# Hybrid encoder layer: gated linear attention, differential attention, bidirectional SSD, final norm

A Trainium2 kernel in Tile, and a series of changes to it. Each change is traced through the code, then its result is given.

The kernel normalizes 16 meta tokens and 512 sequence tokens, transposes them into 16 feature tiles `uh` with low parts `ul`, and runs three mixers (SSD, gated linear attention, differential attention) before the output projection, the residual and the final norm. Most projection weights stream through the two-deep `wpool` on `nc.sync` and are split into two float32r parts, so that most projections are sums of three products in PSUM. Working tiles share the tags "ya", "o", "st", "ev" and "w" in `wk`, and PSUM tiles share `pm` and `pb` with four slots each. The framework records every access to a tile and generates the semaphore waits between engines and transfers; a tile takes a slot of its tag at its first write and gives it up after its last reader.

## The inputs

The reference program's inputs, by name, type and shape:

~~~text
x: float32 [1, 512, 2048]
meta_tokens: float32 [16, 2048]
rel_bias: float32 [32, 4]
final_norm_w: float32 [2048]
norm_w: float32 [1, 2048]
w_in: float32 [1, 2048, 6208]
w_out: float32 [1, 2048, 2048]
gla_wa2: float32 [1, 2, 16, 256]
gla_ba: float32 [1, 2, 256]
gla_norm_w: float32 [1, 128]
diff_lambda: float32 [1, 4, 64]
diff_norm_w: float32 [1, 128]
conv_w: float32 [1, 5, 1536]
conv_b: float32 [1, 1536]
ssd_A_log: float32 [1, 2, 16]
ssd_dt_bias: float32 [1, 2, 16]
ssd_D: float32 [1, 16]
ssd_norm_w: float32 [1, 1024]
~~~

## The kernel

This version passes the check below.

~~~python
from contextlib import ExitStack
import math
import concourse.bass as bass
import concourse.tile as tile
from concourse import mybir
from concourse._compat import with_exitstack
F32 = mybir.dt.float32
F32R = mybir.dt.float32r
U32 = mybir.dt.uint32
AF = mybir.ActivationFunctionType
ALU = mybir.AluOpType
AX = mybir.AxisListType
PSUM = bass.MemoryType.PSUM
DRAM = bass.MemoryType.DRAM
P = 128
NM = 16
S = 512
L = NM + S
HA = NM + 2 * P
HB = L - HA
HL = L // 2
D = 2048
KT = D // P
EPS = 1e-6
NC = 4
C_GQ, C_GK, C_GV, C_GG, C_CODE = 0, 256, 512, 1024, 1536
C_DQ, C_DK, C_DV, C_DG = 1568, 2080, 2592, 3104
C_Z, C_X, C_B, C_C, C_DT = 3616, 4640, 5664, 5920, 6176
NTAB = 1040
LAMBDA_INIT = 0.8 - 0.6 * math.exp(-0.3 * 0)
M_ID, M_LE, M_GE, M_ONE, M_DU, M_GT, M_LT, M_LEC, M_GEC = range(9)
def mm(nc, out, lhsT, rhs, start=True, stop=True):
    nc.tensor.matmul(out, lhsT=lhsT, rhs=rhs, start=start, stop=stop)
@with_exitstack
def encoder_kernel(ctx, tc, x, meta, rel_bias, final_norm_w, norm_w, w_in, w_out, gla_wa2, gla_ba,
                   gla_norm_w, diff_lambda, diff_norm_w, conv_w, conv_b, A_log, dt_bias, ssd_D,
                   ssd_norm_w, masks, umask, onehot, pick, out):
    nc = tc.nc
    ctx.enter_context(nc.allow_low_precision(reason="operands split exactly into two float32r parts"))
    ctx.enter_context(nc.allow_non_contiguous_dma(reason="small parameter rows"))
    const = ctx.enter_context(tc.tile_pool(name="const", bufs=1))
    upool = ctx.enter_context(tc.tile_pool(name="upool", bufs=1))
    wpool = ctx.enter_context(tc.tile_pool(name="wpool", bufs=2))
    wk = ctx.enter_context(tc.tile_pool(name="wk", bufs=1))
    small = ctx.enter_context(tc.tile_pool(name="small", bufs=4))
    dram = ctx.enter_context(tc.tile_pool(name="dram", bufs=1, space=DRAM))
    ps_m = ctx.enter_context(tc.tile_pool(name="ps_m", bufs=4, space=PSUM))
    ps_b = ctx.enter_context(tc.tile_pool(name="ps_b", bufs=4, space=PSUM))
    def pm():
        return ps_m.tile([P, 512], F32, name="pm", tag="pm")
    def pb():
        return ps_b.tile([P, 512], F32, name="pb", tag="pb")
    BUFS = {"ya": 12, "o": 8, "st": 12, "ev": 4, "w": 8}
    def slot(tag, shape=None, dt=F32, name=None):
        return wk.tile(shape or [P, 532], dt, name=name or tag, tag=tag, bufs=BUFS[tag])
    def cpy(out, in_, **kw):
        nc.scalar.activation(out, in_, AF.Copy, **kw)
    tt = nc.vector.tensor_tensor
    ts_ = nc.vector.tensor_scalar
    stt = nc.vector.scalar_tensor_tensor
    gtt = nc.gpsimd.tensor_tensor
    xv = x.rearrange("b (t p) d -> (b t) p d", p=P)
    xt = {}
    def load_x(t):
        for j in range(4):
            xt[t, j] = slot("ya" if t < 2 else "o", [P, 512], name="xt")
            nc.sync.dma_start(xt[t, j], xv[t][:, j * 512:(j + 1) * 512])
    warm = const.tile([P, 1], F32, name="warm")
    nc.vector.memset(warm, 0.0)
    nc.scalar.activation(warm, warm, AF.Exp)
    for i in range(2):
        mt = wpool.tile([P, 1024], F32, name="mt", tag="whi" if i else "wlo")
        nc.sync.dma_start(mt[0:NM], meta[:, i * 1024:(i + 1) * 1024])
        for j in range(2):
            xt[4, 2 * i + j] = mt[:, j * 512:(j + 1) * 512]
    load_x(0)
    mtile = const.tile([P, 5, P], F32, name="masks")
    nc.sync.dma_start(mtile[:, M_ID], masks[M_ID])
    ident = mtile[:, M_ID, :]
    load_x(1)
    vecs = slot("st", [92, P], name="vecs")
    nc.sync.dma_start(vecs[0:16], norm_w.rearrange("o (k p) -> (o k) p", p=P))
    nc.sync.dma_start(vecs[16:76], conv_w.rearrange("o k (j p) -> (o k j) p", p=P))
    nc.sync.dma_start(vecs[76:88], conv_b.rearrange("o (j p) -> (o j) p", p=P))
    nc.sync.dma_start(vecs[88:92].rearrange("h (z k) -> h z k", z=2),
                        gla_ba.rearrange("o z (h k) -> (o h) z k", h=4))
    mhalf = const.tile([P, 8], F32, name="mhalf")
    nc.gpsimd.memset(mhalf, -0.5)
    def rstd(ss, n, cols, rows=P):
        v = small.tile([P, 8], F32, name="rs_v", tag="rs_v")
        r = small.tile([P, 8], F32, name="rs_r", tag="rs_r")
        ts_(v[0:rows, 0:cols], ss, 1.0 / n, EPS, ALU.mult, ALU.add)
        gtt(r[0:rows, 0:cols], v[0:rows, 0:cols], mhalf[0:rows, 0:cols], ALU.pow)
        return r
    def wtile(shape, dt, name, tag):
        if tag is None:
            return wpool.tile(shape, dt, name=name, tag=name)
        return slot(tag, shape, dt, name=name)
    def wsplit(parts, shape, raw_tag=None, tag=None):
        raw = wtile(shape, F32, "wraw", raw_tag)
        for dst, src in parts(raw):
            nc.sync.dma_start(dst, src)
        hi = wtile(shape, F32R, "whi", tag)
        lo = wtile(shape, F32R, "wlo", tag)
        with tc.high_priority():
            cpy(hi, raw)
            tt(lo, raw, hi.bitcast(F32), ALU.subtract)
        return hi, lo
    win = w_in.rearrange("o (k p) c -> p (o k) c", p=P)
    wout = w_out.rearrange("o (k p) c -> p (o k) c", p=P)
    def t1_weights(c0, nk, tag):
        out_ = []
        for k0 in range(0, KT, 8):
            raw = wpool.tile([P, 8, P], F32, name="wraw")
            nc.sync.dma_start(raw, win[:, k0:k0 + 8, c0:c0 + P])
            for i in range(0, 8, nk):
                hi = slot(tag, [P, nk, P], F32R, name="whi")
                lo = slot(tag, [P, nk, P], F32R, name="wlo")
                cpy(hi, raw[:, i:i + nk])
                tt(lo, raw[:, i:i + nk], hi.bitcast(F32), ALU.subtract)
                out_.append((hi, lo))
        return out_
    def t1_half(acc, ws, hf):
        nk = KT // len(ws)
        o, us = (acc[0][:, 0:HA], slice(0, HA)) if hf == 0 else (acc[1][:, 0:HB], slice(HA, L))
        for k in range(KT):
            hi, lo = ws[k // nk]
            for n, (wt, ur) in enumerate(((hi, uh[k]), (hi, ul[k]), (lo, uh[k]))):
                mm(nc, o, wt[:, k % nk, :], ur[:, us], k == 0 and n == 0, k == KT - 1 and n == 2)
    def t1(cols, tokens=True):
        acc = (pm(), pm()) if tokens else (pm(),)
        for kc in range(2):
            ks = slice(kc * 8, kc * 8 + 8)
            c0 = cols[0][0]
            hi, lo = wsplit(lambda raw: [(raw, win[:, ks, c0:c0 + P])], [P, 8, P])
            for kk in range(8):
                k = kc * 8 + kk
                for n, (wt, ur) in enumerate(((hi, uh[k]), (hi, ul[k]), (lo, uh[k]))):
                    first = k == 0 and n == 0
                    last = k == KT - 1 and n == 2
                    if tokens:
                        mm(nc, acc[0][:, 0:HA], wt[:, kk, :], ur[:, 0:HA], first, last)
                        mm(nc, acc[1][:, 0:HB], wt[:, kk, :], ur[:, HA:L], first, last)
                    else:
                        mm(nc, acc[0], wt[:, kk, :], ur[:, NM:L], first, last)
        return acc if tokens else acc[0]
    def take(dst, acc, rows=slice(0, P), **kw):
        cpy(dst[rows, 0:HA], acc[0][rows, 0:HA], **kw)
        cpy(dst[rows, HA:L], acc[1][rows, 0:HB], **kw)
    def t2(src, c0, ah, al, off, order=tuple(range(KT)), nk=2):
        acc = [pm() for _ in range(NC)]
        for n in range(0, KT, nk):
            k0 = order[n]
            hi, lo = wsplit(lambda raw: [(raw, src[:, k0:k0 + nk, c0:c0 + 512])], [P, nk, 512])
            for t in range(NC):
                ts = slice(off + t * P, off + (t + 1) * P)
                for kk in range(nk):
                    k = k0 + kk
                    first = n == 0 and kk == 0
                    last = n == KT - nk and kk == nk - 1
                    mm(nc, acc[t], ah[k][:, ts], hi[:, kk, :], first, False)
                    mm(nc, acc[t], ah[k][:, ts], lo[:, kk, :], False, False)
                    mm(nc, acc[t], al[k][:, ts], hi[:, kk, :], False, last)
        return acc
    def v4(ap):
        return ap.rearrange("p (a b) -> p a b", a=4)
    uh = [upool.tile([P, L], F32R, name=f"uh{k}", tag=f"uh{k}") for k in range(KT)]
    ul = [upool.tile([P, L], F32R, name=f"ul{k}", tag=f"ul{k}") for k in range(KT)]
    b_w = t1_weights(C_B, 4, "st")
    comb_w = []
    for k0 in (0, 8):
        raw = slot("ev", [P, 8, 64], name="wraw")
        for i, c0 in enumerate((C_CODE, C_DT)):
            nc.sync.dma_start(raw[:, :, 32 * i:32 * i + 32], win[:, k0:k0 + 8, c0:c0 + 32])
        w_ = wpool.tile([P, 8, P], F32R, name="whi")
        cpy(w_[:, :, 0:64], raw)
        tt(w_[:, :, 64:P], raw, w_[:, :, 0:64].bitcast(F32), ALU.subtract)
        comb_w.append(w_)
    load_x(2)
    load_x(3)
    def comb_half(acc, hf):
        o, us = (acc[0][:, 0:HA], slice(0, HA)) if hf == 0 else (acc[1][:, 0:HB], slice(HA, L))
        for k in range(KT):
            for n, ur in enumerate((uh[k], ul[k])):
                mm(nc, o, comb_w[k // 8][:, k % 8, :], ur[:, us], k == 0 and n == 0, k == KT - 1 and n == 1)
    vt = const.tile([P, 92], F32, name="vt")
    pv = pb()
    nc.tensor.transpose(pv[:, 0:92], vecs, ident[0:92, 0:92])
    nc.vector.tensor_copy(vt, pv[:, 0:92])
    nw = vt[:, 0:16]
    gba = vt[:, 88:92]
    def normalize(t):
        rows = NM if t == 4 else P
        ss = small.tile([P, 1], F32, name="ss")
        ssq = small.tile([P, 5], F32, name="ssq", bufs=5)
        nc.gpsimd.memset(ssq[:, 4:5], EPS)
        for j in range(4):
            scr = slot("w")
            if j < (2 if t < 2 else 3):
                nc.scalar.activation(scr[0:rows, 0:512], xt[t, j][0:rows], AF.Square, scale=D ** -0.5,
                                     accum_out=ssq[0:rows, j:j + 1])
            else:
                nc.vector.tensor_tensor_reduce(scr[0:rows, 0:512], xt[t, j][0:rows], xt[t, j][0:rows], 1.0 / D, 0.0,
                                               ALU.mult, ALU.add, ssq[0:rows, j:j + 1])
        nc.vector.tensor_reduce(ss[0:rows], ssq[0:rows], AX.X, ALU.add)
        r = small.tile([P, 1], F32, name="r")
        gtt(r[0:rows], ss[0:rows], mhalf[0:rows, 0:1], ALU.pow)
        for j in range(4):
            if j == 3:
                cpy(xt[t, j][0:rows], xt[t, j][0:rows], scale=r[0:rows, 0:1])
            else:
                ts_(xt[t, j][0:rows], xt[t, j][0:rows], r[0:rows, 0:1], None, ALU.mult)
    def features(parts, us):
        for k in range(KT):
            pt = pb()
            n = 0
            for t in parts:
                rows = NM if t == 4 else P
                nc.tensor.transpose(pt[:, n:n + rows], xt[t, k // 4][0:rows, (k % 4) * P:(k % 4 + 1) * P],
                                    ident[0:rows, 0:rows])
                n += rows
            cpy(uh[k][:, us], pt[:, 0:n], scale=nw[:, k:k + 1])
            stt(ul[k][:, us], pt[:, 0:n], nw[:, k:k + 1], uh[k][:, us].bitcast(F32), ALU.mult, ALU.subtract)
    for t in (4, 0, 1):
        normalize(t)
    features((4, 0, 1), slice(0, HA))
    comb_ps, b_ps = (pm(), pm()), (pm(), pm())
    t1_half(b_ps, b_w, 0)
    comb_half(comb_ps, 0)
    for t in (2, 3):
        normalize(t)
    features((2, 3), slice(HA, L))
    t1_half(b_ps, b_w, 1)
    comb_half(comb_ps, 1)
    ut = const.tile([P, P], U32, name="umask")
    nc.sync.dma_start(ut, umask)
    row32 = const.tile([P, 80], F32, name="row32")
    nc.sync.dma_start(row32[:, 0:32], dt_bias.rearrange("o z h -> o (z h)").broadcast_to([P, 32]))
    nc.sync.dma_start(row32[:, 32:64], A_log.rearrange("o z h -> o (z h)").broadcast_to([P, 32]))
    nc.sync.dma_start(row32[:, 64:80], ssd_D.broadcast_to([P, 16]))
    gn = const.tile([P, 2, P], F32, name="gn")
    nc.sync.dma_start(gn[:, 0], gla_norm_w.broadcast_to([P, P]))
    nc.sync.dma_start(gn[:, 1], diff_norm_w.broadcast_to([P, P]))
    ts_(gn[:, 0], gn[:, 0], 0.5, None, ALU.mult)
    ts_(gn[:, 1], gn[:, 1], 1.0 - LAMBDA_INIT, 0.5, ALU.mult, ALU.mult)
    nc.sync.dma_start(mtile[:, 1:5], masks[1:5].rearrange("m p q -> p m q"))
    mstr = slot("w", [P, 4, P], name="mstr")
    nc.sync.dma_start(mstr, masks[5:9].rearrange("m p q -> p m q"))
    pks = slot("w", [P, 32], name="pks")
    nc.sync.dma_start(pks, pick.rearrange("p z h -> p (z h)"))
    pkr = const.tile([P, 32], F32R, name="pkr")
    cpy(pkr, pks)
    cwx = const.tile([P, 5, 8], F32, name="cwx")
    cwb = const.tile([P, 5, 4], F32, name="cwb")
    cvv = vt[:, 16:76].rearrange("p (k j) -> p k j", j=12)
    cbb = const.tile([P, 12], F32, name="cbb")
    ts_(cwx, cvv[:, :, 0:8], 0.25, None, ALU.mult)
    ts_(cwb, cvv[:, :, 8:12], 0.5, None, ALU.mult)
    ts_(cbb[:, 0:8], vt[:, 76:84], 0.25, None, ALU.mult)
    ts_(cbb[:, 8:12], vt[:, 84:88], 0.5, None, ALU.mult)
    comb = const.tile([P, L], F32, name="comb")
    for acc, us, n in ((comb_ps[0], slice(0, HA), HA), (comb_ps[1], slice(HA, L), HB)):
        cpy(comb[0:64, us], acc[64:P, 0:n])
        tt(comb[0:64, us], acc[0:64, 0:n], comb[0:64, us], ALU.add)
    ptd = pb()
    for c in range(NC):
        nc.tensor.transpose(ptd[:, c * P:c * P + 64], comb[0:64, NM + c * P:NM + (c + 1) * P], ident[0:64, 0:64])
    ptm = pb()
    nc.tensor.transpose(ptm[0:NM, 0:64], comb[0:64, 0:NM], ident[0:64, 0:64])
    dts = slot("w", [P, 3, 5, 32], name="dts")
    dtx, sp_e, sp_u = dts[:, 0], dts[:, 1], dts[:, 2]
    nc.gpsimd.memset(dtx, 0.0)
    tt(dtx[:, 0:4], v4(ptd)[:, :, 32:64], row32[:, None, 0:32].broadcast_to([P, 4, 32]), ALU.add)
    tt(dtx[0:NM, 4], ptm[0:NM, 32:64], row32[0:NM, 0:32], ALU.add)
    sp_l = slot("w", [P, 5, 32], name="sp_l")
    dtt = const.tile([P, 5, 32], F32, name="dtt")
    nc.scalar.activation(sp_e, dtx, AF.Abs)
    nc.scalar.activation(sp_e, sp_e, AF.Exp, scale=-1.0)
    ts_(sp_u, sp_e, 1.0, None, ALU.add)
    nc.scalar.activation(sp_l, sp_u, AF.Ln)
    stt(sp_e, sp_u, -1.0, sp_e, ALU.add, ALU.subtract)
    nc.scalar.activation(sp_u, sp_l, AF.Exp, scale=-1.0)
    tt(sp_e, sp_e, sp_u, ALU.mult)
    tt(sp_l, sp_l, sp_e, ALU.subtract)
    stt(dtt, dtx, 0.0, sp_l, ALU.max, ALU.add)
    ea = const.tile([P, 32], F32, name="ea")
    nc.scalar.activation(ea, row32[:, 32:64], AF.Exp)
    at = const.tile([P, 5, 32], F32, name="at")
    stt(at, dtt, -1.0, ea[:, None, :].broadcast_to([P, 5, 32]), ALU.mult, ALU.mult)
    pd = pb()
    for j, (m, z) in enumerate(((M_GT, 0), (M_LE, 0), (M_LT, 1), (M_GE, 1), (M_ONE, 0), (M_ONE, 1))):
        mm(nc, pd[:, j * 64:(j + 1) * 64], mstr[:, m - M_GT] if m >= M_GT else mtile[:, m, :],
           at[:, 0:4, z * 16:z * 16 + 16])
    mm(nc, pd[0:NM, 384:400], mstr[0:NM, 0, 0:NM], at[0:NM, 4, 0:16])
    dec = const.tile([P, 6, 4, 16], F32, name="dec")
    nc.scalar.activation(dec.rearrange("p a b c -> p (a b c)"), pd[:, 0:384], AF.Exp)
    Xs = const.tile([P, 2, 4, 16], F32, name="Xs")
    px = pb()
    for z in range(2):
        mm(nc, px[:, z * 64:(z + 1) * 64], mstr[:, 2 + z], at[:, 0:4, z * 16:z * 16 + 16])
    ts_(Xs[:, 0].rearrange("p c h -> p (c h)"), px[:, 0:64], -1.0, None, ALU.mult)
    nc.vector.tensor_copy(Xs[:, 1].rearrange("p c h -> p (c h)"), px[:, 64:128])
    Xr = slot("w", [P, S], F32R, name="Xr")
    for z in range(2):
        px = pb()
        for c in range(NC):
            mm(nc, px[0:32, c * P:(c + 1) * P], at[:, c, :], mstr[:, 2 + z])
        zs = slice(32 * z, 32 * z + 32)
        cpy(Xr[zs], px[0:32])
        tt(Xr[64 + 32 * z:96 + 32 * z], px[0:32], Xr[zs].bitcast(F32), ALU.subtract)
    xem = const.tile([NM, 16], F32, name="xem")
    nc.scalar.activation(xem, pd[0:NM, 384:400], AF.Exp)
    tt(xem, xem, dtt[0:NM, 4, 0:16], ALU.mult)
    xef = const.tile([P, 2, 4, 16], F32, name="xef")
    tt(xef[:, 0], dtt[:, 0:4, 0:16], dec[:, 0], ALU.mult)
    tt(xef[:, 1], dtt[:, 0:4, 16:32], dec[:, 2], ALU.mult)
    dtd = const.tile([P, 4, 16], F32, name="dtd")
    tt(dtd, dtt[:, 0:4, 0:16], dtt[:, 0:4, 16:32], ALU.subtract)
    def conv_tile(j, tag, cps=None):
        if cps is None:
            cps = t1([(C_X + j * P, P, 0)])
        xp = slot("ev", name="xp")
        nc.gpsimd.memset(xp[:, 0:2], 0.0)
        nc.gpsimd.memset(xp[:, 530:532], 0.0)
        take(xp[:, 2:530], cps)
        cw = cwx[:, :, j] if j < 8 else cwb[:, :, j - 8]
        acc = slot(tag, [P, L], name="acc")
        ts_(acc, xp[:, 0:L], cw[:, 0:1], cbb[:, j:j + 1], ALU.mult, ALU.add)
        for k in range(1, 5):
            stt(acc, xp[:, k:k + L], cw[:, k:k + 1], acc, ALU.mult, ALU.add)
        th = slot("ev", [P, L], name="th")
        nc.scalar.activation(th, acc, AF.Tanh, scale=2.0 if j < 8 else 1.0)
        stt(acc, th, 1.0, acc, ALU.add, ALU.mult)
        return acc
    def hb(ap):
        return ap[:, :, None].broadcast_to([ap.shape[0], ap.shape[1], 64])
    def h3(ap):
        return ap.rearrange("p (h d) -> p h d", d=64)
    def bc(ap):
        return ap[:, :, None].broadcast_to([P, 4, P])
    scd = const.tile([P, 2, NC], F32, name="scd")
    dfac = const.tile([P, NC, 16], F32, name="dfac")
    yacc = {}
    def ssd_decay(g):
        em = []
        for h in range(g * 8, g * 8 + 8):
            dtm = slot("w", [P, 4, P], name="dtm")
            gtt(dtm, mtile[:, None, M_LE, :].broadcast_to([P, 4, P]), bc(dtd[:, :, h]), ALU.mult)
            gtt(dtm, dtm, bc(dtt[:, 0:4, 16 + h]), ALU.add)
            sg = slot("w", [P, 4, P], name="sg")
            for z in range(2):
                px = pb()
                mm(nc, px, pkr[:, z * 16 + h:z * 16 + h + 1].broadcast_to([P, P]), Xr)
                for c in range(NC):
                    if z == 0:
                        nc.scalar.activation(sg[:, c], px[:, c * P:(c + 1) * P], AF.Identity, bias=Xs[:, 0, c, h:h + 1])
                    else:
                        stt(sg[:, c], px[:, c * P:(c + 1) * P], Xs[:, 1, c, h:h + 1], sg[:, c], ALU.subtract, ALU.min)
            m = slot("ya", [P, 4, P], name="m")
            nc.scalar.activation(m, sg, AF.Exp)
            tt(m, m, dtm, ALU.mult)
            em.append(m)
        return em
    def halves(src, hi, lo):
        cpy(hi, src)
        tt(lo, src, hi.bitcast(F32), ALU.subtract)
    def mm3(out, a, b):
        mm(nc, out, a[0], b[0], True, False)
        mm(nc, out, a[0], b[1], False, False)
        mm(nc, out, a[1], b[0], False, True)
    def ssd_group(g, em):
        BT = conv_tile(8 + g, "st", b_ps if g == 0 else None)
        CT = conv_tile(10 + g, "st")
        xfs = [conv_tile(4 * g + j, "o") for j in range(4)]
        G8 = slice(g * 8, g * 8 + 8)
        G8b = slice(16 + g * 8, 24 + g * 8)
        def cs(c):
            return slice(0, NM) if c == 4 else slice(NM + c * P, NM + (c + 1) * P)
        Bt = [slot("st", [P, 4, P], F32R, name="Bt") for _ in range(2)]
        pt = pb()
        for c in range(NC):
            nc.tensor.transpose(pt[:, c * P:(c + 1) * P], BT[:, cs(c)], ident)
        halves(v4(pt), *Bt)
        CTs = [slot("st", [P, L], F32R, name="CTs") for _ in range(2)]
        halves(CT, *CTs)
        Btm = small.tile([NM, P], F32, name="Btm", bufs=2)
        pt = pb()
        nc.tensor.transpose(pt[0:NM, 0:P], BT[:, 0:NM], ident)
        nc.vector.tensor_copy(Btm, pt[0:NM, 0:P])
        sc = slot("st", [P, 4, P], name="sc")
        pt = pb()
        for c in range(NC):
            mm(nc, pt[:, c * P:(c + 1) * P], BT[:, cs(c)], CT[:, cs(c)])
        cpy(sc, v4(pt))
        for c in range(NC):
            junk = small.tile([P, P], F32, name="junk", bufs=2)
            nc.vector.tensor_tensor_reduce(junk, sc[:, c], ident, 1.0, 0.0, ALU.mult, ALU.add, scd[:, g, c:c + 1])
            stt(dfac[:, c, G8], dtt[:, c, G8b], scd[:, g, c:c + 1], row32[:, 64 + g * 8:72 + g * 8],
                ALU.mult, ALU.add)
        xk = {}
        for c in (4, 0, 1, 2, 3):
            rows = NM if c == 4 else P
            pt = pb()
            for j in range(4):
                nc.tensor.transpose(pt[0:rows, j * P:(j + 1) * P], xfs[j][:, cs(c)], ident)
            xk[c] = slot("st", [P, 512], name="xk")
            cpy(xk[c][0:rows], pt[0:rows])
        for c in range(NC):
            py = pb()
            for i, m in enumerate(em):
                if c == 0:
                    tt(m, m, sc, ALU.mult)
                for hh in (slice(0, 64), slice(64, P)):
                    mm(nc, py[hh, i * 64:(i + 1) * 64], m[:, c, hh], xk[c][:, i * 64:(i + 1) * 64])
            ys = slot("o" if g else "ya", [P, 512], name="ya")
            yacc[g, c] = ys
            gtt(h3(ys), h3(xk[c]), hb(dfac[:, c, G8]), ALU.mult)
            tt(ys, py, ys, ALU.add)
        def state(z, c, S0):
            rows = NM if c == 4 else P
            xe = slot("w", [P, 512], name="xe")
            fac = xem[:, G8] if c == 4 else xef[:, z, c, G8]
            gtt(h3(xe[0:rows]), h3(xk[c][0:rows]), hb(fac), ALU.mult)
            p_ = pb()
            if c == 4:
                mm(nc, p_, Btm, xe[0:rows])
            else:
                xs = [slot("w", [P, 512], F32R, name="xs") for _ in range(2)]
                halves(xe, *xs)
                mm3(p_, [b_[:, c] for b_ in Bt], xs)
            Sn = slot("w", [P, 512], name="Sn")
            if S0 is None:
                cpy(Sn, p_)
            else:
                gtt(h3(Sn), h3(S0), hb(dec[:, 4 + z, c, G8]), ALU.mult)
                tt(Sn, p_, Sn, ALU.add)
            return Sn
        def yoff(z, c, S0):
            p_ = pb()
            Ss = [slot("w", [P, 512], F32R, name="Ss") for _ in range(2)]
            halves(S0, *Ss)
            mm3(p_, [c_[:, cs(c)] for c_ in CTs], Ss)
            t_ = slot("w", [P, 512], name="yo")
            tt(h3(t_), h3(p_), hb(dec[:, 1 + 2 * z, c, G8]), ALU.mult)
            gtt(yacc[g, c], yacc[g, c], t_, ALU.add)
        Sf = state(0, 4, None)
        Sb = state(1, 3, None)
        for i in range(4):
            yoff(0, i, Sf)
            if i < 3:
                Sf = state(0, i, Sf)
                yoff(1, 2 - i, Sb)
            if i < 2:
                Sb = state(1, 2 - i, Sb)
    for g in range(2):
        ssd_group(g, ssd_decay(g))
    def tok(acc, tag, cuts, name):
        vf = slot("ev", [P, L], name="vf")
        take(vf, acc)
        main, rest = cuts
        pt = pb()
        for c in range(4):
            nc.tensor.transpose(pt[:, c * P:(c + 1) * P], vf[:, main + c * P:main + (c + 1) * P], ident)
        v = slot(tag, [P, 4, P], name=name)
        nc.vector.tensor_copy(v, v4(pt))
        pt = pb()
        nc.tensor.transpose(pt[0:NM, 0:P], vf[:, rest:rest + NM], ident)
        vm = small.tile([NM, P], F32, name=name + "m", bufs=4 if name == "vd" else 2)
        nc.vector.tensor_copy(vm, pt[0:NM, 0:P])
        return v, vm
    wa = const.tile([32, 4, P], F32, name="wa")
    nc.gpsimd.memset(wa, 0.0)
    for z in range(2):
        nc.gpsimd.dma_start(wa[16 * z:16 * z + 16, :, 64 * z:64 * z + 64],
                            gla_wa2[:, z].rearrange("o r (h k) -> (o r) h k", h=4))
    F, B = slice(0, 64), slice(64, 128)
    og = [slot("o", [P, 512], name="og") for _ in range(NC)]
    def flat(tl):
        return tl.rearrange("p c t -> p (c t)")
    def decays(h, reset):
        t_ = slot("w", [P, L], name="gt")
        G = slot("w", [P, L], name="G")
        for hf in range(2):
            hs = slice(hf * HL, (hf + 1) * HL)
            pg = pb()
            mm(nc, pg[:, 0:HL], wa[:, h, :], comb[0:32, hs])
            nc.scalar.activation(t_[:, hs], pg[:, 0:HL], AF.Abs, bias=gba[:, h:h + 1])
            ts_(G[:, hs], pg[:, 0:HL], gba[:, h:h + 1], 0.0, ALU.add, ALU.min)
        nc.scalar.activation(t_, t_, AF.Exp, scale=-1.0)
        nc.scalar.activation(t_, t_, AF.Ln, bias=1.0)
        X = slot("w", [P, L], name="X")
        tt(G, G, t_, ALU.subtract)
        nc.vector.tensor_tensor_scan(X, reset, G, 0.0, ALU.mult, ALU.add)
        Xx = v4(X[:, NM:L])
        tot = small.tile([P, 4], F32, name="tot", tag="tot")
        mid = small.tile([P, 4], F32, name="mid", tag="mid")
        sin = small.tile([P, 4], F32, name="sin", tag="sin")
        gdec = small.tile([P, 4], F32, name="gdec", tag="gdec")
        zr = small.tile([P, 4], F32, name="zr", tag="zr")
        nc.vector.tensor_copy(tot, Xx[:, :, 127])
        nc.vector.tensor_copy(mid[F], Xx[F, :, 63])
        ts_(mid[B], Xx[B, :, 63], -1.0, None, ALU.mult)
        tt(X[B], G[B], X[B], ALU.subtract)
        nc.vector.tensor_copy(sin[F], mid[F])
        tt(sin[B], mid[B], tot[B], ALU.add)
        nc.scalar.activation(sin, sin, AF.Exp, scale=1.0 / 16)
        nc.scalar.activation(gdec, tot, AF.Exp, scale=1.0 / 16)
        nc.vector.tensor_copy(zr[F], tot[F])
        nc.gpsimd.memset(zr[B], 0.0)
        E = [slot("st", [P, 4, P], name=f"E{i}") for i in range(3)]
        tt(E[0], Xx, bc(mid), ALU.subtract)
        tt(E[2], bc(zr), Xx, ALU.subtract)
        nc.scalar.activation(E[1], E[0], AF.Exp, scale=-1.0 / 16)
        nc.scalar.activation(E[0], E[0], AF.Exp, scale=1.0 / 16)
        nc.scalar.activation(E[2], E[2], AF.Exp, scale=1.0 / 16)
        Em = small.tile([64, NM], F32, name="Em", tag="Em")
        tt(Em, X[F, NM - 1:NM].broadcast_to([64, NM]), X[F, 0:NM], ALU.subtract)
        nc.scalar.activation(Em, Em, AF.Exp, scale=1.0 / 16)
        return E, Em, sin, gdec
    def gla_decays(p):
        reset = slot("w", [P, L], name="reset")
        nc.gpsimd.memset(reset, 1.0)
        nc.gpsimd.memset(reset[:, 0:1], 0.0)
        for c in range(NC):
            nc.gpsimd.memset(reset[:, NM + c * P:NM + c * P + 1], 0.0)
        return [decays(2 * p + i, reset) for i in range(2)]
    def gla_pair(p, dd):
        kps = t1([(C_GK + p * P, P, 0)])
        kf = slot("ev", [P, L], name="kf")
        take(kf, kps)
        qps = t1([(C_GQ + p * P, P, 0)], tokens=False)
        qf = slot("ev", [P, S], name="qf")
        cpy(qf, qps, scale=0.125)
        kout = []
        for i in range(2):
            E, Em, sin, gdec = dd[i]
            hr = slice(64 * i, 64 * i + 64)
            kd = slot("w", [P, L], name="kd")
            for z in (F, B):
                cpy(kd[z], kf[hr])
            tt(flat(E[1]), flat(E[1]), kd[:, NM:L], ALU.mult)
            tt(flat(E[2]), flat(E[2]), kd[:, NM:L], ALU.mult)
            tt(Em, Em, kd[F, 0:NM], ALU.mult)
            pt = pb()
            for c in range(4):
                nc.tensor.transpose(pt[:, c * P:(c + 1) * P], E[2][:, c], ident)
            ko = slot("w", [P, 4, P], name="ko")
            cpy(ko, v4(pt))
            pt = pb()
            nc.tensor.transpose(pt[0:NM, 0:64], Em, ident[0:64, 0:64])
            km = small.tile([NM, 64], F32, name="km", bufs=2)
            nc.vector.tensor_copy(km, pt[0:NM, 0:64])
            kout.append((ko, km))
        for i in range(2):
            E = dd[i][0]
            qd = slot("w", [P, S], name="qd")
            for z in (F, B):
                cpy(qd[z], qf[64 * i:64 * i + 64])
            tt(flat(E[0]), flat(E[0]), qd, ALU.mult)
        after = gla_decays(1) if p == 0 else None
        for i in range(2):
            h = 2 * p + i
            E, Em, sin, gdec = dd[i]
            ko, km = kout[i]
            v, vm = tok(t1([(C_GV + h * P, P, 0)]), "ya", (NM, 0), "gv")
            Sp = slot("w", [P, 4, P], name="Sp")
            nc.gpsimd.memset(Sp[B, 3], 0.0)
            pt = pb()
            mm(nc, pt[0:64, 0:P], km, vm)
            nc.vector.tensor_copy(Sp[F, 0], pt[0:64, 0:P])
            pc = pb()
            for c in range(4):
                mm(nc, pc[:, c * P:(c + 1) * P], ko[:, c], v[:, c])
            for c in range(3):
                stt(Sp[F, c + 1], Sp[F, c], gdec[F, c:c + 1], pc[F, c * P:(c + 1) * P], ALU.mult, ALU.add)
            for c in (3, 2, 1):
                stt(Sp[B, c - 1], Sp[B, c], gdec[B, c:c + 1], pc[B, c * P:(c + 1) * P], ALU.mult, ALU.add)
            tt(Sp, Sp, bc(sin), ALU.mult)
            pf_, pk_ = pb(), pb()
            H0, H1 = slice(0, 64), slice(64, 128)
            for c in range(4):
                pf, pk = pf_[:, c * P:(c + 1) * P], pk_[:, c * P:(c + 1) * P]
                for out_, z, m, n in ((pf, F, H0, H1), (pf, F, H1, H1), (pk, B, H0, H0), (pk, B, H1, H0),
                                      (pf, F, H0, H0), (pk, B, H1, H1)):
                    mm(nc, out_[m, n], E[1][z, c, m], E[0][z, c, n])
            A = slot("w", [P, 4, P], name="A")
            tt(A[H0], v4(pf_[H0]), mtile[H0, None, M_DU, :].broadcast_to([64, 4, P]), ALU.mult)
            tt(A[H1, :, H1], v4(pf_[H1])[:, :, H1], mtile[H1, None, M_DU, H1].broadcast_to([64, 4, 64]), ALU.mult)
            cpy(A[H1, :, H0], v4(pk_[H1])[:, :, H0])
            for hh in (H0, H1):
                nc.vector.copy_predicated(A[hh, :, hh], ut[hh, None, hh].broadcast_to([64, 4, 64]),
                                          v4(pk_[hh])[:, :, hh])
            po = pb()
            for c in range(4):
                mm(nc, po[:, c * P:(c + 1) * P], A[:, c], v[:, c], True, False)
                mm(nc, po[:, c * P:(c + 1) * P], E[0][:, c], Sp[:, c], False, True)
            ss = small.tile([P, 4], F32, name="ssd4")
            for c in range(4):
                junk = small.tile([P, P], F32, name="junk", bufs=2)
                nc.scalar.activation(junk, po[:, c * P:(c + 1) * P], AF.Square, accum_out=ss[:, c:c + 1])
            r = rstd(ss, P, 4)
            for c in range(4):
                ts_(og[c][:, h * P:(h + 1) * P], po[:, c * P:(c + 1) * P], r[:, c:c + 1], None, ALU.mult)
        return after
    dd = gla_decays(0)
    def silu2(g):
        th = slot("ev", [P, 512], name="th")
        nc.scalar.activation(th, g, AF.Tanh, scale=0.5)
        stt(th, th, 1.0, g, ALU.add, ALU.mult)
        return th
    for g in range(2):
        snw = slot("st", [P, 512], name="snw")
        nc.gpsimd.dma_start(snw, ssd_norm_w[:, g * 512:(g + 1) * 512].broadcast_to([P, 512]))
        acc = t2(win, C_Z + g * 512, uh, ul, NM)
        for c in range(NC):
            s_ = silu2(acc[c])
            y = yacc[g, c]
            tt(y, y, s_, ALU.mult)
            ss = small.tile([P, 1], F32, name="ss")
            nc.scalar.activation(s_, y, AF.Square, accum_out=ss)
            r = rstd(ss, 512, 1)
            stt(y, y, r[:, 0:1], snw, ALU.mult, ALU.mult)
    gla_pair(1, gla_pair(0, dd))
    rb = const.tile([32, 4], F32, name="rb")
    nc.gpsimd.dma_start(rb, rel_bias)
    tabd = dram.tile([4, NTAB], F32, name="tabd")
    for i in range(0, NTAB, 512):
        n = min(512, NTAB - i)
        oh = slot("w", [32, 512], name="oh")
        nc.gpsimd.dma_start(oh[:, 0:n], onehot[:, i:i + n])
        p_ = pb()
        mm(nc, p_[0:4, 0:n], rb, oh[:, 0:n])
        tb = slot("w", [4, 512], name="tb")
        nc.vector.tensor_copy(tb[:, 0:n], p_[0:4, 0:n])
        nc.gpsimd.dma_start(tabd[:, i:i + n], tb[:, 0:n])
    tabr = dram.tile([4, P, NTAB], F32, name="tabr")
    for h in range(4):
        nc.gpsimd.dma_start(tabr[h], tabd[h:h + 1, :].broadcast_to([P, NTAB]))
    lp = slot("w", [P, 4, 64], name="lp")
    nc.gpsimd.dma_start(lp.rearrange("p a b -> p (a b)"),
                        diff_lambda.rearrange("o a b -> o (a b)").broadcast_to([P, 256]))
    ls = const.tile([P, 4], F32, name="ls")
    for i in range(2):
        tt(lp[:, 2 * i], lp[:, 2 * i], lp[:, 2 * i + 1], ALU.mult)
        nc.vector.tensor_reduce(ls[:, i:i + 1], lp[:, 2 * i], AX.X, ALU.add)
    nc.scalar.activation(ls[:, 0:2], ls[:, 0:2], AF.Exp)
    stt(ls[:, 2:3], ls[:, 1:2], -LAMBDA_INIT, ls[:, 0:1], ALU.add, ALU.subtract)
    nlam = ls[:, 2:3]
    vd = [tok(t1([(C_DV + h * P, P, 0)]), "ya", (0, 512), "vd") for h in range(4)]
    od = [slot("ya", [P, 512], name="od") for _ in range(NC)]
    def attention(h):
        bt = wk.tile([P, 912], F32, name="bt", tag="bt", bufs=1)
        r0 = tabr[h, 0:1, 0:1]
        nc.gpsimd.dma_start(bt, bass.AP(tensor=r0.tensor, offset=r0.offset + 127, ap=[[NTAB - 1, P], [1, 912]]))
        kps = t1([(C_DK + h * P, P, 0)])
        kh = [slot("st", [P, L], F32R, name="kh") for _ in range(2)]
        kl = [slot("st", [P, L], F32R, name="kl") for _ in range(2)]
        AB = [(slice(64 * i, 64 * i + 64), slice(64 - 64 * i, 128 - 64 * i)) for i in range(2)]
        for i, (a, b) in enumerate(AB):
            for ps, us, n in ((kps[0], slice(0, HA), HA), (kps[1], slice(HA, L), HB)):
                for r_ in (a, b):
                    cpy(kh[i][r_, us], ps[a, 0:n])
                    tt(kl[i][r_, us], ps[a, 0:n], kh[i][a, us].bitcast(F32), ALU.subtract)
        qps = t1([(C_DQ + h * P, P, 0)], tokens=False)
        qs = [slot("st", [P, S], F32R, name="qs") for _ in range(2)]
        for i, (a, b) in enumerate(AB):
            cpy(qs[i][a], qps[a], scale=0.125)
            stt(qs[i][b], qps[a], 0.125, qs[i][a].bitcast(F32), ALU.mult, ALU.subtract)
        return bt, kh, kl, qs
    def softmax(h, b, src):
        bt, kh, kl, qs = src
        bs = slice(b * P, (b + 1) * P)
        sm = small.tile([P, 8], F32, name="sm")
        pr = []
        for i in range(2):
            p = slot("w", [P, L], name="p")
            for hf in range(2):
                hs = slice(hf * HL, (hf + 1) * HL)
                ps = pb()
                mm(nc, ps[:, 0:HL], qs[i][:, bs], kh[i][:, hs], True, False)
                mm(nc, ps[:, 0:HL], qs[i][:, bs], kl[i][:, hs], False, True)
                b0 = P * (3 - b) + hf * HL
                nc.vector.tensor_tensor_reduce(p[:, hs], ps[:, 0:HL], bt[:, b0:b0 + HL], 1.0, -3.0e38,
                                               ALU.add, ALU.max, sm[:, 2 * hf + i:2 * hf + i + 1])
            pr.append(p)
        tt(sm[:, 4:6], sm[:, 0:2], sm[:, 2:4], ALU.max)
        ts_(sm[:, 4:6], sm[:, 4:6], -1.0, None, ALU.mult)
        for i in range(2):
            nc.scalar.activation(pr[i], pr[i], AF.Exp, bias=sm[:, 4 + i:5 + i], accum_out=sm[:, 6 + i:7 + i])
        rr = small.tile([P, 4], F32, name="rr")
        nc.vector.reciprocal(rr[:, 0:2], sm[:, 6:8])
        stt(rr[:, 2:3], rr[:, 1:2], nlam, sm[:, 6:7], ALU.mult, ALU.mult)
        stt(pr[0], pr[1], rr[:, 2:3], pr[0], ALU.mult, ALU.add)
        return pr[0], rr
    def values(h, b, w_, rr):
        v, vm = vd[h]
        pt = pb()
        for c in range(4):
            nc.tensor.transpose(pt[:, c * P:(c + 1) * P], w_[:, c * P:(c + 1) * P], ident)
        wT = slot("w", [P, 512], name="wT")
        cpy(wT, pt)
        po = pb()
        nc.tensor.transpose(po[0:NM, 128:256], w_[:, 512:528], ident)
        wT2 = small.tile([NM, P], F32, name="wT2", bufs=2)
        nc.vector.tensor_copy(wT2, po[0:NM, 128:256])
        for c in range(4):
            mm(nc, po[:, 0:P], wT[:, c * P:(c + 1) * P], v[:, c], c == 0, False)
        mm(nc, po[:, 0:P], wT2, vm, False, True)
        junk = small.tile([P, P], F32, name="junk", bufs=2)
        ss = small.tile([P, 1], F32, name="ss")
        nc.scalar.activation(junk, po[:, 0:P], AF.Square, scale=rr[:, 0:1], accum_out=ss)
        r = rstd(ss, P, 1)
        ts_(od[b][:, h * P:(h + 1) * P], po[:, 0:P], r[:, 0:1], rr[:, 0:1], ALU.mult, ALU.mult)
    pend = None
    for h in range(4):
        src = attention(h)
        for b in range(NC):
            w_, rr = softmax(h, b, src)
            if pend:
                values(*pend)
            pend = (h, b, w_, rr)
    values(*pend)
    for o_, i, col in ((og, 0, C_GG), (od, 1, C_DG)):
        for c in range(NC):
            gtt(v4(o_[c]), v4(o_[c]), gn[:, i][:, None, :].broadcast_to([P, 4, P]), ALU.mult)
        acc = t2(win, col, uh, ul, NM)
        for c in range(NC):
            s_ = silu2(acc[c])
            tt(o_[c], o_[c], s_, ALU.mult)
    korder = tuple(range(8, 16)) + tuple(range(0, 4)) + tuple(range(4, 8))
    mh, ml = [None] * KT, [None] * KT
    for k in korder:
        pt = pb()
        for c in range(NC):
            src, j = (og[c], k) if k < 4 else ((od[c], k - 4) if k < 8 else (yacc[(k - 8) // 4, c], k % 4))
            nc.tensor.transpose(pt[:, c * P:(c + 1) * P], src[:, j * P:(j + 1) * P], ident)
        mh[k] = upool.tile([P, S], F32R, name=f"mh{k}", tag=f"uh{k}")
        ml[k] = upool.tile([P, S], F32R, name=f"ml{k}", tag=f"ul{k}")
        cpy(mh[k], pt)
        tt(ml[k], pt, mh[k].bitcast(F32), ALU.subtract)
    hx, fw = {}, []
    for b in range(4):
        f = slot("st", [P, 512], name="fw")
        nc.scalar.dma_start(f, final_norm_w.rearrange("(o d) -> o d", o=1)[:, b * 512:(b + 1) * 512].broadcast_to([P, 512]))
        fw.append(f)
        for t in range(NC):
            hx[t, b] = slot("ya" if b < 2 else "o", [P, 512], name="hx")
            nc.scalar.dma_start(hx[t, b], xv[t][:, b * 512:(b + 1) * 512])
    hss = const.tile([P, 4, 5], F32, name="hss")
    nc.gpsimd.memset(hss[:, :, 3], EPS)
    ov = out.rearrange("(t p) d -> t p d", p=P)
    def residual(t, b, acc):
        tt(hx[t, b], acc, hx[t, b], ALU.add)
        junk = slot("ev", [P, 512], name="junk")
        nc.scalar.activation(junk, hx[t, b], AF.Square, scale=D ** -0.5, accum_out=hss[:, t, b:b + 1])
    def out_products(o, t, k, hi, lo, first, last):
        ts = slice(t * P, (t + 1) * P)
        mm(nc, o, mh[k][:, ts], hi, first, False)
        mm(nc, o, mh[k][:, ts], lo, False, False)
        mm(nc, o, ml[k][:, ts], hi, False, last)
    for b in range(3):
        acc = t2(wout, b * 512, mh, ml, 0, korder)
        for t in range(NC):
            residual(t, b, acc[t])
        for t in range(NC):
            gtt(hx[t, b], hx[t, b], fw[b], ALU.mult)
    acc = [pm() for _ in range(NC)]
    kept = []
    nc.vector.tensor_reduce(hss[:, :, 4], hss[:, :, 0:4], AX.X, ALU.add)
    for n in range(0, KT, 2):
        k0 = korder[n]
        if n in (8, 10):
            ws = [(k, *wsplit(lambda raw: [(raw, wout[:, k:k + 1, 1536:2048])], [P, 1, 512], None, "w"))
                  for k in (k0, k0 + 1)]
            ws = [(k, hi[:, 0, :], lo[:, 0, :]) for k, hi, lo in ws]
        else:
            hi, lo = wsplit(lambda raw: [(raw, wout[:, k0:k0 + 2, 1536:2048])], [P, 2, 512])
            ws = [(k0 + i, hi[:, i, :], lo[:, i, :]) for i in range(2)]
        if n >= 8:
            kept += ws
            continue
        for t in range(NC):
            for k, hi, lo in ws:
                out_products(acc[t], t, k, hi, lo, k == korder[0], False)
    for t in range(NC):
        for k, hi, lo in kept:
            out_products(acc[t], t, k, hi, lo, False, k == korder[-1])
        with tc.high_priority():
            tt(hx[t, 3], acc[t], hx[t, 3], ALU.add)
            junk = slot("ev", [P, 512], name="junk")
            ss = small.tile([P, 1], F32, name="ss")
            nc.vector.tensor_tensor_reduce(junk, hx[t, 3], hx[t, 3], 1.0 / D, hss[:, t, 4:5], ALU.mult, ALU.add, ss)
            r = small.tile([P, 1], F32, name="r")
            gtt(r, ss, mhalf[:, 0:1], ALU.pow)
            cpy(hx[t, 0], hx[t, 0], scale=r[:, 0:1])
            cpy(hx[t, 1], hx[t, 1], scale=r[:, 0:1])
            ts_(hx[t, 2], hx[t, 2], r[:, 0:1], None, ALU.mult)
            stt(hx[t, 3], hx[t, 3], r[:, 0:1], fw[3], ALU.mult, ALU.mult)
            for b in (2, 0, 3, 1):
                nc.sync.dma_start(ov[t][:, b * 512:(b + 1) * 512], hx[t, b])
_INS = ['x', 'meta_tokens', 'rel_bias', 'final_norm_w', 'norm_w', 'w_in', 'w_out', 'gla_wa2', 'gla_ba',
        'gla_norm_w', 'diff_lambda', 'diff_norm_w', 'conv_w', 'conv_b', 'ssd_A_log', 'ssd_dt_bias',
        'ssd_D', 'ssd_norm_w']
def _consts():
    import numpy as np
    i = np.arange(P)
    r, c = i[:, None], i[None, :]
    masks = np.stack([r == c, r <= c, r >= c, r + c >= 0, r + c >= 0, r > c, r < c,
                      (r <= c) * 1.0 - (r < 64), (r >= c) * 1.0 - (r >= 64)]).astype(np.float32)
    masks[M_DU] = 1.0 + np.eye(P, dtype=np.float32)
    umask = (r > c).astype(np.uint32)
    rel = np.arange(NTAB) - (S + NM - 1)
    n = np.abs(rel)
    nf = np.maximum(n, 1).astype(np.float32)
    large = 8 + (np.log(nf / np.float32(8)) / np.float32(math.log(16.0)) * np.float32(8)).astype(np.int32)
    large = np.minimum(large, 15)
    bucket = np.where(rel > 0, 16, 0) + np.where(n < 8, n, large)
    onehot = (np.arange(32)[:, None] == bucket[None, :]).astype(np.float32)
    pick = np.zeros((P, 2, 16), np.float32)
    for z in range(2):
        for h in range(16):
            pick[48 * z + h, z, h] = pick[64 + 48 * z + h, z, h] = 1.0
    return {'masks': masks, 'umask': umask, 'onehot': onehot, 'pick': pick}
def build(arrays):
    import concourse.bacc as bacc
    nc = bacc.Bacc("TRN2", target_bir_lowering=False, num_devices=1)
    args = [nc.dram_tensor(k, v.shape, mybir.dt.from_np(v.dtype), kind="ExternalInput").ap()
            for k, v in arrays.items()]
    args.append(nc.dram_tensor("out_0_dram", (S, D), F32, kind="ExternalOutput").ap())
    with tile.TileContext(nc, schedule_with_timeline_sim=True) as tc:
        encoder_kernel(tc, *args)
    return nc
def kernel(**inputs):
    import numpy as np
    from concourse.bass_utils import run_bass_kernel_spmd
    arrays = {f"in_{k}_dram": np.ascontiguousarray(inputs[k]) for k in _INS}
    arrays.update({f"in_{k}_dram": v for k, v in _consts().items()})
    nc = build(arrays)
    r = run_bass_kernel_spmd(nc, [arrays], core_ids=[0])
    return r.results[0]["out_0_dram"].reshape(1, S, D)
~~~

## The check

Each version is built for the chip and then run in the instruction-level simulator with its race detector on. The run must end, and the outputs must be finite and agree with the reference within bounds. A version can fail by a data race (a PSUM bank conflict among them), a semaphore race, a deadlock, NaN or inf, wrong values, a read of memory that it has not written, or a refusal by the build. The simulator fills memory that was never written with NaN and refuses most reads of bytes that still belong to an earlier tile. Tile gives a tile its slot at its first write; tiles of one tag take their slots in the order in which the code first writes them, while other ready work may be reordered; a deadlock over slots is found when the kernel is built.

## Change 1, to the kernel above

~~~diff
--- before.py
+++ after.py
@@ -632,12 +632,12 @@
         mm(nc, p_[0:4, 0:n], rb, oh[:, 0:n])
         tb = slot("w", [4, 512], name="tb")
         nc.vector.tensor_copy(tb[:, 0:n], p_[0:4, 0:n])
-        nc.gpsimd.dma_start(tabd[:, i:i + n], tb[:, 0:n])
+        nc.sync.dma_start(tabd[:, i:i + n], tb[:, 0:n])
     tabr = dram.tile([4, P, NTAB], F32, name="tabr")
     for h in range(4):
-        nc.gpsimd.dma_start(tabr[h], tabd[h:h + 1, :].broadcast_to([P, NTAB]))
+        nc.sync.dma_start(tabr[h], tabd[h:h + 1, :].broadcast_to([P, NTAB]))
     lp = slot("w", [P, 4, 64], name="lp")
-    nc.gpsimd.dma_start(lp.rearrange("p a b -> p (a b)"),
+    nc.sync.dma_start(lp.rearrange("p a b -> p (a b)"),
                         diff_lambda.rearrange("o a b -> o (a b)").broadcast_to([P, 256]))
     ls = const.tile([P, 4], F32, name="ls")
     for i in range(2):
~~~

The stores of `tb` into `tabd`, the broadcasts of `tabd` into `tabr` and the load of `lp` are issued from `nc.sync` instead of `nc.gpsimd`. Two things are to be checked: whether the hand-built read of `tabr` into `bt` on `nc.gpsimd` starts only after the `tabr` writes have landed, and whether each `tabr` broadcast starts only after all stores into `tabd` have landed.

The read in `attention` is built from `r0 = tabr[h, 0:1, 0:1]` and keeps `tensor=r0.tensor`, so it is an access to the tile `tabr`. With step `NTAB - 1` = 1039 and base 127, partition p reads entries 127 - p to 1038 - p of row p, inside the 1040 that the broadcast for `h` writes. That dependence gives the read a wait on the broadcast's completion. The Trainium skill's DMA page says that a shared queue would not order two transfers and that the full semaphore count does, so the split between `nc.sync` and `nc.gpsimd` removes nothing.

`range(0, NTAB, 512)` makes three stores, of 512, 512 and 16 columns. `tabd[h:h + 1, :]` spans all 1040, so each of the four broadcasts depends on all three stores. Each store waits for the copy into `tb`, whose matmul is fed by `rb` and `oh` from `nc.gpsimd`. `lp` takes a "w" slot whose earlier readers need only loads written above it. No wait points forward on `nc.sync`, and every read finds landed data.

Verdict: it passes the check.

Result: the version passed the check.

## Change 2, to the kernel above

~~~diff
--- before.py
+++ after.py
@@ -622,12 +622,12 @@
             stt(y, y, r[:, 0:1], snw, ALU.mult, ALU.mult)
     gla_pair(1, gla_pair(0, dd))
     rb = const.tile([32, 4], F32, name="rb")
-    nc.gpsimd.dma_start(rb, rel_bias)
+    nc.sync.dma_start(rb, rel_bias)
     tabd = dram.tile([4, NTAB], F32, name="tabd")
     for i in range(0, NTAB, 512):
         n = min(512, NTAB - i)
         oh = slot("w", [32, 512], name="oh")
-        nc.gpsimd.dma_start(oh[:, 0:n], onehot[:, i:i + n])
+        nc.sync.dma_start(oh[:, 0:n], onehot[:, i:i + n])
         p_ = pb()
         mm(nc, p_[0:4, 0:n], rb, oh[:, 0:n])
         tb = slot("w", [4, 512], name="tb")
~~~

The loads of `rel_bias` into `rb` and of the `onehot` pieces into `oh` are issued from `nc.sync` instead of `nc.gpsimd`. Two things are to be checked: whether each `oh` load can obtain its "w" slot without needing a transfer queued behind it on `nc.sync`, and whether the matmul into `p_` waits for both `rb` and `oh` to land.

The tag "w" has eight slots. The last eight "w" tiles written before the first `oh` belong to `gla_pair(1, ...)`: `kd`, `ko`, two `qd`, then `Sp` and `A` twice. Their readers depend on the weights that `t1` loads for `C_GK`, `C_GQ` and `C_GV`, all written above the `oh` loop. The loads written behind it on `nc.sync` feed none of those readers. The loop itself uses three `oh` and three `tb`, six tiles for eight slots; an `oh` is released by its matmul and a `tb` by its store on `nc.gpsimd`. Each slot wait therefore ends without a later `nc.sync` transfer.

`mm(nc, p_[0:4, 0:n], rb, oh[:, 0:n])` reads the whole of `rb` and columns 0 to n - 1 of `oh`, with n = 512, 512 and 16. One transfer writes `rb` and one writes exactly `oh[:, 0:n]`, so the matmul has a wait on each completion, and a completion count is full only when every engine's data has landed. In the last trip columns 16 to 511 are neither written nor read.

Verdict: it passes the check.

Result: the version passed the check.

## Change 3, to the kernel above

~~~diff
--- before.py
+++ after.py
@@ -610,7 +610,7 @@
         return th
     for g in range(2):
         snw = slot("st", [P, 512], name="snw")
-        nc.gpsimd.dma_start(snw, ssd_norm_w[:, g * 512:(g + 1) * 512].broadcast_to([P, 512]))
+        nc.sync.dma_start(snw, ssd_norm_w[:, g * 512:(g + 1) * 512].broadcast_to([P, 512]))
         acc = t2(win, C_Z + g * 512, uh, ul, NM)
         for c in range(NC):
             s_ = silu2(acc[c])
~~~

The broadcast load of `ssd_norm_w` into `snw` is issued from `nc.sync` instead of `nc.gpsimd`. Two things are to be checked: whether the "st" slot that `snw` takes comes free without depending on a weight load queued behind it on `nc.sync`, and whether the `stt` that scales `y` reads `snw` only after the whole load has landed.

The tag "st" has twelve slots. `ssd_group` for g = 1 writes twelve such tiles: `BT`, `CT`, two `Bt`, two `CTs`, `sc` and five `xk`. `gla_decays(0)` then writes six, the two triples `E`, which stay until `gla_pair(0, dd)`. The two `snw` tiles bring the held slots to eight of twelve, so they need no slot but those that tiles of the second group release; the `E` tiles, first written before them, need `wa` from `nc.gpsimd` and no load behind `snw`. The readers of those tiles, in `state`, `yoff` and the lines above them, use weights that `conv_tile` loads for tiles 9, 11 and 4 to 7, written earlier. The `C_Z` loads of `t2` behind `snw` feed only `acc`, which none of those readers touches, so no circle forms on `nc.sync`.

`stt(y, y, r[:, 0:1], snw, ALU.mult, ALU.mult)` reads 128 partitions by 512 columns, and one transfer writes exactly that region. The `stt` waits for that transfer's full count of 16, which is reached only when all participating engines have landed their data. Each `g` has its own `snw` tile, so the second load cannot overwrite what the first group's four `stt` still read.

Verdict: it passes the check.

Result: the version passed the check.

## Change 4, to the kernel above

~~~diff
--- before.py
+++ after.py
@@ -68,8 +68,21 @@
     warm = const.tile([P, 1], F32, name="warm")
     nc.vector.memset(warm, 0.0)
     nc.scalar.activation(warm, warm, AF.Exp)
+    zp = const.tile([P, 15, 64], F32, name="zp")
+    nc.vector.memset(zp, 0.0)
+    vz = [zp[:, 2 * i:2 * i + 2].rearrange("p a b -> p (a b)") for i in range(4)]
+    wz = [zp[:, 8 + 2 * i:10 + 2 * i].rearrange("p a b -> p (a b)") for i in range(2)]
+    kz = [zp[:, 12 + i] for i in range(2)]
+    ez = [zp[:, 14, NM * i:NM * i + NM] for i in range(4)]
+    XE = const.tile([96, 512], F32R, name="XE")
+    BE = const.tile([96, P], F32R, name="BE")
+    RB = const.tile([96, 4], F32R, name="RB")
+    cpy(XE, zp[0:96, 0:8].rearrange("p a b -> p (a b)"))
+    cpy(BE, vz[0][0:96])
+    cpy(RB, vz[0][0:96, 0:4])
     for i in range(2):
         mt = wpool.tile([P, 1024], F32, name="mt", tag="whi" if i else "wlo")
+        nc.gpsimd.memset(mt, 0.0)
         nc.sync.dma_start(mt[0:NM], meta[:, i * 1024:(i + 1) * 1024])
         for j in range(2):
             xt[4, 2 * i + j] = mt[:, j * 512:(j + 1) * 512]
@@ -215,10 +228,8 @@
             pt = pb()
             n = 0
             for t in parts:
-                rows = NM if t == 4 else P
-                nc.tensor.transpose(pt[:, n:n + rows], xt[t, k // 4][0:rows, (k % 4) * P:(k % 4 + 1) * P],
-                                    ident[0:rows, 0:rows])
-                n += rows
+                nc.tensor.transpose(pt[:, n:n + P], xt[t, k // 4][:, (k % 4) * P:(k % 4 + 1) * P], ident)
+                n += NM if t == 4 else P
             cpy(uh[k][:, us], pt[:, 0:n], scale=nw[:, k:k + 1])
             stt(ul[k][:, us], pt[:, 0:n], nw[:, k:k + 1], uh[k][:, us].bitcast(F32), ALU.mult, ALU.subtract)
     for t in (4, 0, 1):
~~~

Zeroed constants `zp`, `XE`, `BE` and `RB` are added, `mt` is cleared before its load, and `features` transposes all 128 rows of every part while still advancing by `NM` after the meta part. Two things are to be checked: whether the new `const` tiles fit in SBUF beside the existing pools, and whether columns of `pt` from `NM` on finally hold the later parts' transposes.

`zp` takes 15 x 64 x 4 = 3840 bytes per partition, `XE` 2048, `BE` 512 and `RB` 16, padded to 32: together 6432 bytes more in `const`. With tiles padded to 32 bytes, the starting pools hold 14208 (`const`), 32 x 2112 = 67584 (`upool`), 3 x 2 x 4096 = 24576 (`wpool`), 96192 (`wk`) and 8608 (`small`), in all 211168. In `wk` that is 12 x 2048 for "ya", 20 x 2112 for "o" and "st", 12 x 2144 for "ev" and "w", and 3648 for `bt`. The Trainium skill's SBUF page gives 224 KiB less a 16 KiB reserve, 212992 bytes, so at most 1824 were spare. The new total is 217600. `small`, the last SBUF pool opened, finds at most 4000 bytes for its 8608.

In `features((4, 0, 1), ...)` the meta transpose writes columns 0 to 127, and the next, starting at 16, overwrites 16 to 143. The Tensor Engine completes them in program order, so the columns would hold the right parts. The build ends before that matters, because `small` cannot be placed.

Verdict: the build refuses it.

Result: the version was refused by the build.

~~~text
ValueError: Not enough space for pool "small" with 8.40625 kb per partition, max_allocated=0 in MemoryType.SB. There was 3.75 kb per partition left
  Pool allocated at kernel.py:45
  line 849, in kernel: nc = build(arrays)
  line 842, in build: encoder_kernel(tc, *args)
~~~

## Change 5, to the kernel above

~~~diff
--- before.py
+++ after.py
@@ -580,13 +580,11 @@
             H0, H1 = slice(0, 64), slice(64, 128)
             for c in range(4):
                 pf, pk = pf_[:, c * P:(c + 1) * P], pk_[:, c * P:(c + 1) * P]
-                for out_, z, m, n in ((pf, F, H0, H1), (pf, F, H1, H1), (pk, B, H0, H0), (pk, B, H1, H0),
+                for out_, z, m, n in ((pf, F, H0, H1), (pf, F, H1, H1), (pk, B, H0, H0), (pf, B, H1, H0),
                                       (pf, F, H0, H0), (pk, B, H1, H1)):
                     mm(nc, out_[m, n], E[1][z, c, m], E[0][z, c, n])
             A = slot("w", [P, 4, P], name="A")
-            tt(A[H0], v4(pf_[H0]), mtile[H0, None, M_DU, :].broadcast_to([64, 4, P]), ALU.mult)
-            tt(A[H1, :, H1], v4(pf_[H1])[:, :, H1], mtile[H1, None, M_DU, H1].broadcast_to([64, 4, 64]), ALU.mult)
-            cpy(A[H1, :, H0], v4(pk_[H1])[:, :, H0])
+            tt(A, v4(pf_), mtile[:, None, M_DU, :].broadcast_to([P, 4, P]), ALU.mult)
             for hh in (H0, H1):
                 nc.vector.copy_predicated(A[hh, :, hh], ut[hh, None, hh].broadcast_to([64, 4, 64]),
                                           v4(pk_[hh])[:, :, hh])
~~~

The `B` product for rows `H1`, columns `H0` goes to `pf` instead of `pk`, and one `tt` over all of `pf_` replaces three writes of `A`. Two things are to be checked: whether each block of `pf_` holds its intended product when that `tt` reads it, and whether `M_DU` multiplies the `H1`, `H0` block by one.

The products written to `pf_` take their stationary operand from `E[1][z, c, m]`: three use `z` = `F`, partitions 0 to 63, and the changed one uses `B`, partitions 64 to 127. Those are different row tiles of the array. For c = 0 the second product, `(pf, F, H1, H1)`, writes partitions 64 to 127 of the bank of `pf_`, columns 64 to 127. The fourth, `(pf, B, H1, H0)`, writes the same partitions of that bank, columns 0 to 63. Between them stands only `(pk, B, H0, H0)`, on another bank, and there is no wait. The Trainium skill's PSUM page says that different row tiles may not write one bank and quadrant at the same time and that software must order them; disjoint columns do not help. Each of the four blocks has a writer, but these two writes collide, which is an error on the chip too, with 64 columns per matmul.

`masks[M_DU] = 1.0 + np.eye(P, ...)` is one everywhere off the diagonal, so the `H1`, `H0` block is multiplied by one. The second place holds; the race at `pf_` comes before the `tt`.

Verdict: it fails with a data race.

Result: the version failed with a data race.

~~~text
PsumBankConflict: PSUM bank conflict (core 0): PE WRITE(pb_4166) and the earlier PE WRITE(pb_4166) both use PSUM bank 6, partitions 64-95, and nothing orders them: the earlier instruction is PE instruction #2319 and engine PE is only synchronized with PE instructions through #2278. PSUM collision: two Tensor Engine matmuls from different row tiles (stationary operands at SBUF partitions 0 and 64, tiling mode 64x64) write the same PSUM bank quadrant (partitions 64-127 and 64-127) without ordering. The PE array runs different row tiles of one tiling mode concurrently; on trn2 this is NRT error 1004 (PSUM_COLLISION) at 4 or more fp32 columns per matmul and silently wrong sums at 1-2 columns. Order the two with a semaphore wait, or put them on different banks. (neuron-cc's scheduler fences such pairs, in a pass concourse does not run; Tile serializes the accesses to each PSUM bank.)
[cut]
~~~

## Change 6, to the kernel above

~~~diff
--- before.py
+++ after.py
@@ -259,14 +259,19 @@
     ts_(cbb[:, 0:8], vt[:, 76:84], 0.25, None, ALU.mult)
     ts_(cbb[:, 8:12], vt[:, 84:88], 0.5, None, ALU.mult)
     comb = const.tile([P, L], F32, name="comb")
+    nc.gpsimd.memset(comb[64:P], 0.0)
     for acc, us, n in ((comb_ps[0], slice(0, HA), HA), (comb_ps[1], slice(HA, L), HB)):
         cpy(comb[0:64, us], acc[64:P, 0:n])
         tt(comb[0:64, us], acc[0:64, 0:n], comb[0:64, us], ALU.add)
     ptd = pb()
     for c in range(NC):
-        nc.tensor.transpose(ptd[:, c * P:c * P + 64], comb[0:64, NM + c * P:NM + (c + 1) * P], ident[0:64, 0:64])
+        nc.tensor.transpose(ptd[:, c * P:(c + 1) * P], comb[:, NM + c * P:NM + (c + 1) * P], ident)
     ptm = pb()
-    nc.tensor.transpose(ptm[0:NM, 0:64], comb[0:64, 0:NM], ident[0:64, 0:64])
+    nc.tensor.transpose(ptm[0:NM, 0:P], comb[:, 0:NM], ident)
+    CS = const.tile([96, L], F32R, name="CS")
+    cpy(CS[0:32], comb[0:32])
+    cpy(CS[64:96], comb[0:32])
+    tt(CS[32:64], comb[0:32], CS[0:32].bitcast(F32), ALU.subtract)
     dts = slot("w", [P, 3, 5, 32], name="dts")
     dtx, sp_e, sp_u = dts[:, 0], dts[:, 1], dts[:, 2]
     nc.gpsimd.memset(dtx, 0.0)
~~~

Rows 64 to 127 of `comb` are zeroed, its transposes into `ptd` and `ptm` cover all 128 rows, and a `const` tile `CS` receives split copies of `comb[0:32]`. Two things are to be checked: whether `CS` fits in SBUF beside the existing pools, and whether the columns of `ptd` and `ptm` read for `dtx` still hold the transposed dt rows.

`CS` is `[96, L]` in float32r, so it takes 528 x 4 = 2112 bytes per partition in `const`, whatever its number of rows. With tiles padded to 32 bytes, the five SBUF pools of the starting kernel hold 14208 (`const`), 67584 (`upool`: 32 tiles of 2112), 24576 (`wpool`: three tags, two slots, 4096), 96192 (`wk`) and 8608 (`small`), which is 211168. A partition offers about 208 KiB, 224 KiB less the 16 KiB of descriptor scratch, so at most 1824 bytes were free. With `CS` the total is 213280, at least 288 too many. `const`, `upool`, `wpool` and `wk` are opened first; `small` comes last, and its tags no longer fit in what is left.

The transposes put row r of `comb` in column r of each 128-column group. The dt features are rows 32 to 63, so `v4(ptd)[:, :, 32:64]` and `ptm[0:NM, 32:64]` still read them, and rows 64 to 127 are zeroed over all of `L`. The second place holds, but the build stops at the allocation of `small`.

Verdict: the build refuses it.

Result: the version was refused by the build.

~~~text
ValueError: Not enough space for pool "small" with 8.40625 kb per partition, max_allocated=0 in MemoryType.SB. There was 7.96875 kb per partition left
  Pool allocated at kernel.py:45
  line 843, in kernel: nc = build(arrays)
  line 836, in build: encoder_kernel(tc, *args)
~~~

## Change 7, to the kernel above

~~~diff
--- before.py
+++ after.py
@@ -584,9 +584,7 @@
                                       (pf, F, H0, H0), (pk, B, H1, H1)):
                     mm(nc, out_[m, n], E[1][z, c, m], E[0][z, c, n])
             A = slot("w", [P, 4, P], name="A")
-            tt(A[H0], v4(pf_[H0]), mtile[H0, None, M_DU, :].broadcast_to([64, 4, P]), ALU.mult)
-            tt(A[H1, :, H1], v4(pf_[H1])[:, :, H1], mtile[H1, None, M_DU, H1].broadcast_to([64, 4, 64]), ALU.mult)
-            cpy(A[H1, :, H0], v4(pk_[H1])[:, :, H0])
+            tt(A, v4(pf_), mtile[:, None, M_DU, :].broadcast_to([P, 4, P]), ALU.mult)
             for hh in (H0, H1):
                 nc.vector.copy_predicated(A[hh, :, hh], ut[hh, None, hh].broadcast_to([64, 4, 64]),
                                           v4(pk_[hh])[:, :, hh])
~~~

One `tt` that multiplies all of `pf_` by `M_DU` replaces the two partial multiplies and the copy from `pk_` that filled `A`; the matmuls are unchanged. Two things are to be checked: whether every element of `pf_` that the `tt` reads was written by a matmul into that tile, and whether `A[H1, :, H0]` receives the `B` product that `po` needs.

For each `c` the matmuls into `pf_` are `(pf, F, H0, H1)`, `(pf, F, H1, H1)` and `(pf, F, H0, H0)`. The other three products go to `pk_`, among them `(pk, B, H1, H0)`. So on partitions 64 to 127 columns 0 to 63 of each 128-column group of `pf_` have no writer: 4 x 64 = 256 of the 512 columns. `pf_` is one of the four slots of `pb`, reused since the start of the kernel, and those bytes still belong to an earlier tile of that tag. `tt(A, v4(pf_), ...)` spans all 128 partitions and 512 columns, so it reads them, and that read is refused.

The copy from `pk_[H1]` was what brought the `B` product into `A[H1, :, H0]`. `copy_predicated` touches only `A[hh, :, hh]`, the two diagonal blocks, so nothing else brings that product into the block. `M_DU` is one there, and the leftover would pass unchanged into `A`, which is the stationary operand of the `po` matmuls. A chip would raise no refusal and would compute wrong attention output from the stale block.

Verdict: it reads memory that it has not written, or goes out of bounds.

Result: the version read memory that it had not written, or went out of bounds.

~~~text
RuntimeError: Attempt to read data for psum tensor pb_4166 (id: 179) accessed memory that's potentially conflicting with
  - pb_4138 (line 52, id: 175)
~~~
